# A change to a kernel

A Trainium2 kernel in Tile. Each change is traced through the code before it is run; then its result is given, and at the end why.

## The inputs

From the reference program:

~~~python
D_MODEL = 2048
BATCH = 1
SEQ = 256
DEPTH = 2
HEAD_DIM = 128
N_HEADS_NSA = 8
N_KV_NSA = 2
N_HEADS_SB = 8
D_MIX = (N_HEADS_NSA + N_HEADS_SB) * HEAD_DIM
ROPE_DIM = HEAD_DIM // 4
ROPE_THETA = 500000.0
CMP_BLOCK = 32
CMP_STRIDE = 16
CMP_HIDDEN = 256
SLC_BLOCK = 64
SLC_TOP_N = 16
WINDOW = 512
Q_BLOCK = 128
N_BRANCH = 3
D_FF = ((8 * D_MODEL + 3 * 256 - 1) // (3 * 256)) * 256
EPS = 1e-6
NEG_INF = -1e30
FORCE_SCORE = 1e4
NEG_SCORE = -1e4
SPLIT_SIZES = [N_HEADS_NSA * HEAD_DIM] + [N_KV_NSA * HEAD_DIM] * 6 + [N_BRANCH * N_HEADS_NSA] + [N_HEADS_SB * HEAD_DIM] * 3
D_IN = sum(SPLIT_SIZES)
kernel_name = 'hybrid_nsa_stickbreaking_trunk'
_drawn_inputs = setup_inputs
def setup_inputs(seed: int = 0) -> dict:
    key = jax.random.key(seed)
    ks = jax.random.split(key, 16)
    f32 = jnp.float32
    def nrm(k, shape, scale):
        return jax.random.normal(k, shape, f32) * scale
    L = DEPTH
    return {
        'x': nrm(ks[0], (BATCH, SEQ, D_MODEL), 1.0),
        'positions': jnp.broadcast_to(jnp.arange(SEQ, dtype=jnp.int32)[None, :], (BATCH, SEQ)),
        'norm_mix': 1.0 + nrm(ks[1], (L, D_MODEL), 0.02),
        'w_in': nrm(ks[2], (L, D_MODEL, D_IN), D_MODEL ** -0.5),
        'b_gate': nrm(ks[3], (L, N_BRANCH * N_HEADS_NSA), 0.01),
        'cmp_pos': nrm(ks[4], (L, CMP_BLOCK, HEAD_DIM), 0.1),
        'w_cmp_k1': nrm(ks[5], (L, CMP_BLOCK * HEAD_DIM, CMP_HIDDEN), (CMP_BLOCK * HEAD_DIM) ** -0.5),
        'w_cmp_k2': nrm(ks[6], (L, CMP_HIDDEN, HEAD_DIM), CMP_HIDDEN ** -0.5),
        'w_cmp_v1': nrm(ks[7], (L, CMP_BLOCK * HEAD_DIM, CMP_HIDDEN), (CMP_BLOCK * HEAD_DIM) ** -0.5),
        'w_cmp_v2': nrm(ks[8], (L, CMP_HIDDEN, HEAD_DIM), CMP_HIDDEN ** -0.5),
        'norm_grp': 1.0 + nrm(ks[9], (L, D_MIX), 0.02),
        'w_out': nrm(ks[10], (L, D_MIX, D_MODEL), D_MIX ** -0.5),
        'norm_ffn': 1.0 + nrm(ks[11], (L, D_MODEL), 0.02),
        'w_gate': nrm(ks[12], (L, D_MODEL, D_FF), D_MODEL ** -0.5),
        'w_up': nrm(ks[13], (L, D_MODEL, D_FF), D_MODEL ** -0.5),
        'w_down': nrm(ks[14], (L, D_FF, D_MODEL), D_FF ** -0.5),
        'norm_final': 1.0 + nrm(ks[15], (D_MODEL,), 0.02),
    }
def setup_inputs(seed=0):
    import zlib
    import numpy as np
    out = dict(_drawn_inputs(seed))
    spreads = {}
    factors = {'b_gate': 8.0, 'norm_grp': 2.755, 'norm_ffn': 3.888, 'norm_final': 2.746}
    for name, (base, spread) in spreads.items():
        noise = np.random.default_rng([zlib.crc32(name.encode()), seed]).standard_normal(out[name].shape)
        drawn = base * np.exp(spread * noise) if base else spread * noise
        out[name] = jnp.asarray(drawn.astype(out[name].dtype))
    for name, factor in factors.items():
        out[name] = (out[name] * factor).astype(out[name].dtype)
    return out
~~~

## The kernel

This version passes the check below.

~~~python
from contextlib import ExitStack
import concourse.bass as bass
import concourse.tile as tile
from concourse import mybir
from concourse._compat import with_exitstack
F32 = mybir.dt.float32
F32R = mybir.dt.float32r
I32 = mybir.dt.int32
AF = mybir.ActivationFunctionType
OP = mybir.AluOpType
AX = mybir.AxisListType.X
P = 128
D = 2048
S = 256
DEPTH = 2
D_IN = 5656
D_FF = 5632
KT = D // P
NFF = D_FF // 512
KFF = D_FF // P
NCMP = 15
EPS = 1e-6
NEG = -1e30
SCALE = 128 ** -0.5
EXPLN = "natural_log_exp_and_others"
SILU = "silu_and_others"
FF_PARTS = [(0, 6), (6, 11)]
C_ID, C_NEG, C_CNEG, C_COK, C_D1, C_D0, C_MT, C_BM, C_INV, C_END = (
    0, 128, 384, 416, 448, 960, 1472, 1728, 1732, 1748)
IN_CHUNKS = [
    ("ck", [(1024, 256), (2560, 24)]),
    ("cv", [(1280, 256)]),
    ("k", [(1536, 128), (2048, 128), (1664, 128), (2176, 128)]),
    ("v", [(1792, 128), (2304, 128), (1920, 128), (2432, 128)]),
    ("qn0", [(0, 512)]),
    ("qn1", [(512, 512)]),
    ("sq0", [(2584, 512)]),
    ("sk0", [(3608, 512)]),
    ("sv0", [(4632, 512)]),
    ("sq1", [(3096, 512)]),
    ("sk1", [(4120, 512)]),
    ("sv1", [(5144, 512)]),
]
class Item:
    def __init__(self, mat, name, cols, kts, k0, k1):
        self.mat, self.name, self.cols, self.kts = mat, name, cols, kts
        self.k0, self.k1 = k0, k1
        self.first, self.last = kts[0] == k0, kts[-1] == k1 - 1
        self.w = sum(c[1] for c in cols)
        self.n = len(kts) * self.w
def plan():
    def tiles(mat, name, cols, k1, k0=0):
        w = sum(c[1] for c in cols)
        step = max(1, min(4, 1024 // w))
        return [Item(mat, name, cols, list(range(k, min(k1, k + step))), k0, k1) for k in range(k0, k1, step)]
    main = {name: tiles("w_in", name, cols, KT) for name, cols in IN_CHUNKS}
    ck = tiles("w_cmp_k1", "wk", [(0, 256)], 32)
    cv = tiles("w_cmp_v1", "wv", [(0, 256)], 32)
    seq = []
    for name, _ in IN_CHUNKS:
        for j, t in enumerate(main[name]):
            seq.append(t)
            if name == "k" and ck and j >= 1:
                seq.append(ck.pop(0))
            elif name == "v" and j == 0:
                seq += ck
                ck = []
            elif (name == "v" and j >= 4) or name == "qn0":
                if cv:
                    seq.append(cv.pop(0))
    o = [tiles("w_out", f"o{c}", [(512 * c, 512)], KT) for c in range(4)]
    seq += o[0][:6] + o[1][:6] + o[0][6:] + o[1][6:] + o[2] + o[3]
    for c0, c1 in FF_PARTS:
        for c in range(c0, c1):
            for m, n in (("w_gate", "g"), ("w_up", "u")):
                seq += tiles(m, f"{n}{c}", [(512 * c, 512)], KT)
        for c in range(4):
            seq += tiles("w_down", f"d{c}", [(512 * c, 512)], 4 * c1, 4 * c0)
    off = 0
    for t in seq:
        t.off = off
        off += P * t.n
    return seq, off
def pi_parts(scale, bits, n):
    from fractions import Fraction
    rest = Fraction(2 * 314159265358979323846264338327950288419716939937510582097494459230781640628620899,
                    10 ** 80) * scale
    out = []
    for _ in range(n):
        e = 0
        while rest >= Fraction(2) ** (e + 1):
            e += 1
        while rest < Fraction(2) ** e:
            e -= 1
        q = Fraction(2) ** (e - bits + 1)
        part = (rest // q) * q
        out.append(float(part))
        rest -= part
    return out
@with_exitstack
def trunk(ctx: ExitStack, tc: tile.TileContext, x, positions, cst, gT, gfin, bgate, posT, w2, ws, out):
    nc = tc.nc
    V, A, T = nc.vector, nc.scalar, nc.tensor
    items, total = plan()
    seq = [(l, t) for l in range(DEPTH) for t in items]
    cp = ctx.enter_context(tc.tile_pool(name="cp", bufs=1))
    hp = ctx.enter_context(tc.tile_pool(name="hp", bufs=1))
    xp = ctx.enter_context(tc.tile_pool(name="xp", bufs=5))
    wp = ctx.enter_context(tc.tile_pool(name="wp", bufs=4))
    sm = ctx.enter_context(tc.tile_pool(name="sm", bufs=4))
    ps = ctx.enter_context(tc.tile_pool(name="ps", bufs=1, space=bass.MemoryType.PSUM))
    ctx.enter_context(tc.manual_schedule())
    def acc():
        return ps.tile([P, 512], F32, tag="acc", name="acc", bufs=4)
    def tmp_ps():
        return ps.tile([P, 512], F32, tag="t", name="tps", bufs=3)
    def o_ps():
        return ps.tile([P, 512], F32, tag="o", name="ops", bufs=1)
    AHEAD_DMA, AHEAD_SPLIT = 5, 3
    raw, parts = {}, {}
    ptr = [0, 0]
    def load_next():
        i = ptr[0]
        l, t = seq[i]
        r = wp.tile([P, 1024], F32, tag="raw", name="raw", bufs=5)
        nc.sync.dma_start(r[:, :t.n], bass.AP(tensor=ws[l].tensor, offset=ws[l].offset + t.off,
                                              ap=[[t.n, P], [1, t.n]]))
        raw[i] = r
        ptr[0] += 1
    def split_next():
        i = ptr[1]
        n = seq[i][1].n
        r = raw.pop(i)
        hi = wp.tile([P, 1024], F32R, tag="hi", name="hi", bufs=4)
        lo = wp.tile([P, 1024], F32R, tag="lo", name="lo", bufs=4)
        A.activation(hi[:, :n], r[:, :n], AF.Copy)
        V.tensor_tensor(lo[:, :n], r[:, :n], hi[:, :n].bitcast(F32), op=OP.subtract)
        parts[i] = (hi, lo)
        ptr[1] += 1
    def prefetch(i):
        while ptr[0] < min(len(seq), i + 1 + AHEAD_DMA):
            if ptr[1] < ptr[0] - 4:
                split_next()
            load_next()
        while ptr[1] < min(len(seq), i + 1 + AHEAD_SPLIT):
            split_next()
    active = []
    def spawn(g):
        active.append(g)
    def start(g):
        next(g)
        active.append(g)
    def step(lst):
        for g in list(lst):
            try:
                next(g)
            except StopIteration:
                lst.remove(g)
    def drain():
        while active:
            step(active)
    flags = set()
    cs = cp.tile([P, C_END], F32, name="cs")
    gt = cp.tile([P, 3 * DEPTH, KT], F32, name="gt")
    bgb = cp.tile([P, DEPTH, 24], F32, name="bgb")
    pT = cp.tile([P, DEPTH, 32], F32, name="pT")
    w2t = cp.tile([P, DEPTH, 2, 2, P], F32, name="w2t")
    posi = cp.tile([P, 3], I32, name="posi")
    h = hp.tile([P, 2, D], F32, name="h")
    ident = cs[:, C_ID:C_ID + P]
    mneg = cs[:, C_NEG:C_NEG + 256]
    cneg = cs[:, C_CNEG:C_CNEG + 32].rearrange("p (a b) -> p a b", a=2)
    cok = cs[:, C_COK:C_COK + 32].rearrange("p (a b) -> p a b", a=2)
    keep1 = cs[:, C_D1:C_D1 + 512]
    keep0 = cs[:, C_D0:C_D0 + 512]
    mT = cs[:, C_MT:C_MT + 256].rearrange("p (a b) -> p a b", a=2)
    bm = cs[:, C_BM:C_BM + 4]
    inv = cs[:, C_INV:C_INV + 16]
    def quad(c):
        return slice(512 * c, 512 * c + 512)
    nc.sync.dma_start(cs[:, :P], cst[:, :P])
    nc.sync.dma_start(gt, gT)
    xs = x.rearrange("o (t p) d -> p (o t) d", p=P)
    for c in range(4):
        nc.sync.dma_start(h[:, :, quad(c)], xs[:, :, quad(c)])
        if c < 3:
            load_next()
    nc.sync.dma_start(cs[:, P:], cst[:, P:])
    nc.sync.dma_start(bgb, bass.AP(tensor=bgate.tensor, offset=bgate.offset, ap=[[0, P], [24, DEPTH], [1, 24]]))
    nc.sync.dma_start(pT, posT)
    nc.sync.dma_start(w2t, w2)
    V.memset(posi, 0)
    for t in range(2):
        nc.sync.dma_start(posi[:, t:t + 1], bass.AP(tensor=positions.tensor, offset=positions.offset + P * t,
                                                    ap=[[1, P], [1, 1]]))
    for g in range(2):
        nc.sync.dma_start(posi[NCMP * g:NCMP * g + NCMP, 2:3],
                          bass.AP(tensor=positions.tensor, offset=positions.offset + 31,
                                  ap=[[16, NCMP], [1, 1]]))
    cc = cp.tile([P, 3, 32], F32, name="cc")
    sn = cp.tile([P, 3, 32], F32, name="sn")
    def tables():
        MAGIC = 1.5 * 2.0 ** 23
        PI = 3.1415925
        pf = sm.tile([P, 3], F32, name="pf", bufs=1)
        ang = sm.tile([P, 3, 16], F32, name="ang", bufs=1)
        nn = sm.tile([P, 3, 16], F32, name="nn", bufs=1)
        V.tensor_copy(pf, posi)
        V.tensor_tensor(ang, pf[:, :, None].to_broadcast([P, 3, 16]), inv[:, None, :].to_broadcast([P, 3, 16]),
                        op=OP.mult)
        for scale, bits, n in ((4096, 7, 8), (1, 12, 4)):
            V.tensor_scalar(nn, ang, 1.0 / (6.283185307179586 * scale), None, op0=OP.mult)
            V.tensor_scalar(nn, nn, MAGIC, None, op0=OP.add)
            V.tensor_scalar(nn, nn, -MAGIC, None, op0=OP.add)
            for p in pi_parts(scale, bits, n):
                V.scalar_tensor_tensor(ang, nn, -p, ang, op0=OP.mult, op1=OP.add)
        yield
        c2 = sm.tile([P, 3, 16], F32, name="c2", bufs=1)
        V.tensor_scalar(c2, ang, 1.5707963267948966, None, op0=OP.add)
        V.tensor_scalar(nn, c2, PI, None, op0=OP.is_gt)
        V.scalar_tensor_tensor(c2, nn, -6.283185307179586, c2, op0=OP.mult, op1=OP.add)
        V.tensor_scalar(ang, ang, -PI, PI, op0=OP.max, op1=OP.min)
        V.tensor_scalar(c2, c2, -PI, PI, op0=OP.max, op1=OP.min)
        yield
        for half in range(2):
            sl = slice(16 * half, 16 * half + 16)
            A.activation(cc[:, :, sl], c2, AF.Sin)
            A.activation(sn[:, :, sl], ang, AF.Sin, scale=2.0 * half - 1.0)
        A.preload_act_table_set(EXPLN)
    def rope(X, tmp, idx, np_=P):
        n = X.shape[1]
        cb = cc[:np_, idx:idx + 1, :].to_broadcast([np_, n, 32])
        t = tmp[:np_, :2 * n * 32].rearrange("p (b n d) -> p b n d", b=2, n=n)
        V.tensor_tensor(t[:, 0], X[:, :, 0:32], cb, op=OP.mult)
        V.tensor_tensor(t[:, 1, :, 0:16], X[:, :, 16:32],
                        sn[:np_, idx:idx + 1, 0:16].to_broadcast([np_, n, 16]), op=OP.mult)
        V.tensor_tensor(t[:, 1, :, 16:32], X[:, :, 0:16],
                        sn[:np_, idx:idx + 1, 16:32].to_broadcast([np_, n, 16]), op=OP.mult)
        V.tensor_tensor(X[:, :, 0:32], t[:, 0], t[:, 1], op=OP.add)
    def rsqrt_a(ss, v, r, count):
        V.tensor_scalar(v, ss, 1.0 / count, EPS, op0=OP.mult, op1=OP.add)
    def rsqrt_b(v, r):
        A.activation(r, v, AF.Ln)
        A.activation(r, r, AF.Exp, scale=-0.5)
    def rsqrt_c(v, r, q):
        V.tensor_tensor(q, r, r, op=OP.mult)
        V.tensor_tensor(q, q, v, op=OP.mult)
        V.tensor_scalar(q, q, -0.5, 1.5, op0=OP.mult, op1=OP.add)
        V.tensor_tensor(r, r, q, op=OP.mult)
    class Norm:
        def __init__(self):
            self.ss = sm.tile([P, 2, 4], F32, tag="nss", name="nss", bufs=2)
            self.r = sm.tile([P, 2], F32, tag="nr", name="nr", bufs=2)
        def square(self, c, scr):
            for t in range(2):
                A.activation(scr, h[:, t, quad(c)], AF.Square, accum_out=self.ss[:, t, c:c + 1])
        def finish(self):
            v = sm.tile([P, 2], F32, tag="nv", name="nv", bufs=2)
            q = sm.tile([P, 2], F32, tag="nq", name="nq", bufs=2)
            V.tensor_reduce(v, self.ss, axis=AX, op=OP.add)
            rsqrt_a(v, v, self.r, D)
            rsqrt_b(v, self.r)
            rsqrt_c(v, self.r, q)
    def new_x():
        return [None] * 4
    def xt_alloc(X, c):
        X[c] = (xp.tile([P, 4, S], F32R, tag="xh", name="xh", bufs=5),
                xp.tile([P, 4, S], F32R, tag="xl", name="xl", bufs=5))
    def xt_half(X, c, t, src, g, tmp):
        pt = tmp_ps()
        for j in range(4):
            T.transpose(pt[:, j * P:(j + 1) * P], src[:, j * P:(j + 1) * P], ident)
        xh, xl = X[c]
        sl = slice(t * P, t * P + P)
        tv = tmp.rearrange("p (a b) -> p a b", a=4)
        V.tensor_tensor(tv, pt.rearrange("p (a b) -> p a b", a=4),
                        g[:, 4 * c:4 * c + 4, None].to_broadcast([P, 4, P]), op=OP.mult)
        A.activation(xh[:, :, sl], tv, AF.Copy)
        V.tensor_tensor(xl[:, :, sl], tv, xh[:, :, sl].bitcast(F32), op=OP.subtract)
    tmpp = ctx.enter_context(tc.tile_pool(name="tmpp", bufs=1))
    def tmp512(name="scr"):
        return tmpp.tile([P, 512], F32, tag="scr", name=name, bufs=3)
    def xt_gen(X, c, srcs, g, ready=None):
        if ready is not None:
            while ready not in flags:
                yield
        xt_alloc(X, c)
        for t in range(2):
            xt_half(X, c, t, srcs(t), g, tmp512())
            yield
    def mm(i, accs, X):
        it = seq[i][1]
        hi, lo = parts[i]
        for j, kt in enumerate(it.kts):
            xh, xl = X(kt)
            sl = slice(j * it.w, (j + 1) * it.w)
            for t in range(2):
                o = accs[t][:, :it.w]
                a = xh[:, kt % 4, t * P:t * P + P]
                b = xl[:, kt % 4, t * P:t * P + P]
                T.matmul(o, a, hi[:, sl], start=(kt == it.k0), stop=False)
                T.matmul(o, a, lo[:, sl], start=False, stop=False)
                T.matmul(o, b, hi[:, sl], start=False, stop=(kt == it.k1 - 1))
    norm = Norm()
    X = new_x()
    for c in range(4):
        norm.square(c, tmp512())
        xt_alloc(X, c)
        for t in range(2):
            xt_half(X, c, t, h[:, t, quad(c)], gt[:, 0, :], tmp512())
    A.preload_act_table_set(EXPLN)
    norm.finish()
    spawn(tables())
    pos = 0
    for l in range(DEPTH):
        g_mix, g_grp, g_ffn = gt[:, 3 * l, :], gt[:, 3 * l + 1, :], gt[:, 3 * l + 2, :]
        flags.clear()
        with ExitStack() as actx:
            ap = actx.enter_context(tc.tile_pool(name=f"ap{l}", bufs=1))
            r = norm.r
            rq = sm.tile([P, 2], F32, tag="rq", name="rq", bufs=2)
            def big(name):
                return ap.tile([P, 1024], F32, tag="big", name=name, bufs=9)
            def nat(name="nat"):
                return ap.tile([P, 512], F32, tag="nat", name=name, bufs=4)
            def w512(name):
                return ap.tile([P, 512], F32, tag="w", name=name, bufs=8)
            gates = ap.tile([P, 2, 24], F32, name="gates")
            pc = ap.tile([P, 2, 4, 32], F32, name="pc")
            hrep = ap.tile([P, 2, 2, 4, 32], F32, name="hrep")
            kcT = ap.tile([P, 2, 16], F32, name="kcT")
            vcb = ap.tile([P, 2, 4, P], F32, name="vcb")
            kc = ap.tile([32, P], F32, name="kc")
            rt = ap.tile([P, 256], F32, name="rt")
            big_t = {}
            on = {}
            def prep():
                V.memset(pc, 0.0)
                V.memset(hrep, 0.0)
                V.memset(kcT, 0.0)
                V.tensor_scalar(rq, r, SCALE, None, op0=OP.mult)
                yield
            def evac(dst, src, t, s):
                if t == 0:
                    A.activation(dst, src, AF.Copy, scale=s[:, t:t + 1])
                else:
                    V.tensor_scalar(dst, src, s[:, t:t + 1], None, op0=OP.mult)
            flat = {}
            def c_chunk(which, accs):
                ns = []
                for t in range(2):
                    n = nat()
                    evac(n[:, :256], accs[t][:, :256], t, r)
                    ns.append(n)
                    if which == "ck":
                        V.scalar_tensor_tensor(gates[:, t, :], accs[t][:, 256:280], r[:, t:t + 1], bgb[:, l, :],
                                               op0=OP.mult, op1=OP.add)
                yield
                if which == "ck":
                    A.activation(gates, gates, AF.Exp, scale=-1.0)
                    V.tensor_scalar(gates, gates, 1.0, None, op0=OP.add)
                    V.reciprocal(gates, gates)
                pt = tmp_ps()
                for g in range(2):
                    for t in range(2):
                        T.transpose(pt[:, g * 256 + t * P:g * 256 + t * P + P], ns[t][:, g * P:(g + 1) * P], ident)
                tT = nat("tT")
                A.activation(tT, pt, AF.Copy)
                yield
                while which == "cv" and "wk" not in flags:
                    yield
                fr = ap.tile([P, 32, 60], F32R, tag="fr", name="fr", bufs=1)
                for a in range(2):
                    ft = w512("ft")
                    fv = ft[:, :480].rearrange("p (j g m) -> p j g m", j=16, g=2)
                    src = tT.rearrange("p (g m j) -> p j g m", g=2, m=16)[:, :, :, a:a + NCMP]
                    V.tensor_tensor(fv, src, pT[:, l, 16 * a:16 * a + 16][:, :, None, None].to_broadcast(
                        [P, 16, 2, NCMP]), op=OP.add)
                    f3 = ft[:, :480].rearrange("p (j n) -> p j n", j=16)
                    sl = slice(16 * a, 16 * a + 16)
                    A.activation(fr[:, sl, 0:30], f3, AF.Copy)
                    V.tensor_tensor(fr[:, sl, 30:60], f3, fr[:, sl, 0:30].bitcast(F32), op=OP.subtract)
                    yield
                flat[which] = fr
            def cmp_mm(i, o, fr):
                it = seq[i][1]
                hi, lo = parts[i]
                for j, kt in enumerate(it.kts):
                    sl = slice(j * 256, j * 256 + 256)
                    T.matmul(o[:60, :256], fr[:, kt, :], hi[:, sl], start=(kt == 0), stop=False)
                    T.matmul(o[:60, :256], fr[:, kt, :], lo[:, sl], start=False, stop=(kt == 31))
            def c_tail(which, o):
                k = 0 if which == "ck" else 1
                hs = w512("hs")
                A.activation(hs[:60, :256], o[:60, :256], AF.Copy)
                yield
                pt = tmp_ps()
                for j in range(2):
                    T.transpose(pt[:, j * 60:j * 60 + 60], hs[:60, j * P:(j + 1) * P], ident[:60, :60])
                pv = pt[:, :120].rearrange("p (j n) -> p j n", j=2)
                ht = w512("ht")
                u = ht[:, 0:60].rearrange("p (j n) -> p j n", j=2)
                y = ht[:, 64:124].rearrange("p (j n) -> p j n", j=2)
                A.activation(u, pv[:, :, 0:30], AF.Copy)
                V.tensor_tensor(u, u, pv[:, :, 30:60], op=OP.add)
                V.tensor_tensor(y, u, u, op=OP.mult)
                V.tensor_scalar(y, y, 0.044715, 1.0, op0=OP.mult, op1=OP.add)
                V.tensor_tensor(y, y, u, op=OP.mult)
                yield
                A.activation(y, y, AF.Exp, scale=-2.0 * 0.7978845608028654)
                V.tensor_scalar(y, y, 1.0, None, op0=OP.add)
                V.reciprocal(y, y)
                V.tensor_tensor(u, u, y, op=OP.mult)
                yield
                if k == 0:
                    pk = tmp_ps()
                    for j in range(2):
                        T.matmul(pk[:30, :P], u[:, j, :], w2t[:, l, 0, j, :], start=(j == 0), stop=(j == 1))
                    A.activation(kc[:30, :], pk[:30, :P], AF.Copy)
                    rope(kc[:30, None, :], rt, 2, 30)
                    yield
                    pk = tmp_ps()
                    T.transpose(pk[:, :30], kc[:30, :], ident[:30, :30])
                    A.activation(kcT[:, :, 0:NCMP], pk[:, :30].rearrange("p (g n) -> p g n", g=2), AF.Copy)
                else:
                    for j in range(2):
                        V.tensor_copy(hrep[:, j, :, :, 0:NCMP],
                                      u[:, j, :].rearrange("p (g n) -> p g n", g=2)[:, :, None, :].to_broadcast(
                                          [P, 2, 4, NCMP]))
                    yield
                    pk = tmp_ps()
                    for g in range(2):
                        for j in range(2):
                            T.matmul(pk[:, g * P:(g + 1) * P], hrep[:, j, g].rearrange("p r n -> p (r n)"),
                                     w2t[:, l, 1, j, :], start=(j == 0), stop=(j == 1))
                    for g in range(2):
                        V.tensor_tensor(vcb[:, g], pk[:, None, g * P:(g + 1) * P].to_broadcast([P, 4, P]),
                                        bm[:, :, None].to_broadcast([P, 4, P]), op=OP.mult)
                flags.add(which)
            def qk_chunk(name, accs):
                sc = rq if name[0] == "q" or name[:2] == "sq" else r
                ns = []
                for t in range(2):
                    n = nat()
                    evac(n, accs[t], t, sc)
                    ns.append(n)
                yield
                if name[0] != "s":
                    for t in range(2):
                        rope(ns[t].rearrange("p (n d) -> p n d", n=4), rt, t)
                    yield
                dst = big(name)
                dv = dst.rearrange("p (n s) -> p n s", n=4)
                for t in range(2):
                    pt = tmp_ps()
                    for j in range(4):
                        T.transpose(pt[:, j * P:(j + 1) * P], ns[t][:, j * P:(j + 1) * P], ident)
                    A.activation(dv[:, :, t * P:(t + 1) * P], pt.rearrange("p (n s) -> p n s", n=4), AF.Copy)
                    yield
                big_t[name] = dv
                flags.add(name)
            def v_chunk(name, accs):
                dst = big(name)
                dv = dst.rearrange("p (t d) -> p t d", t=2)
                for t in range(2):
                    evac(dv[:, t], accs[t], t, r)
                big_t[name] = dv
                flags.add(name)
                yield
            obank = {}
            def nsa_unit(g, rr, qi):
                hd = 4 * g + rr
                q = big_t[f"qn{g}"][:, rr, qi * P:(qi + 1) * P]
                n = P * (qi + 1)
                kt_ = big_t["k"]
                s = tmp_ps()
                sv = s[:, :2 * n].rearrange("p (b k) -> p b k", b=2)
                T.matmul(sv, q, kt_[:, 2 * g:2 * g + 2, 0:n], start=True, stop=True)
                pr = w512("pr")
                pv = pr[:, :2 * n].rearrange("p (b k) -> p b k", b=2)
                st = sm.tile([P, 3, 2], F32, tag="st", name="st", bufs=8)
                for b in range(2):
                    V.tensor_tensor_reduce(pv[:, b], sv[:, b], mneg[:, 256 - n:], 1.0, -3e38, OP.add, OP.max,
                                           st[:, 0, b:b + 1])
                V.tensor_scalar(st[:, 0], st[:, 0], -1.0, None, op0=OP.mult)
                yield
                for b in range(2):
                    A.activation(pv[:, b], pv[:, b], AF.Exp, bias=st[:, 0, b:b + 1], accum_out=st[:, 1, b:b + 1])
                yield
                V.reciprocal(st[:, 1], st[:, 1])
                gv = gates[:, qi, :].rearrange("p (b h) -> p b h", b=3)
                V.tensor_tensor(st[:, 2], st[:, 1], gv[:, 1:3, hd], op=OP.mult)
                for b in range(2):
                    V.tensor_scalar(pv[:, b], pv[:, b], st[:, 2, b:b + 1], None, op0=OP.mult)
                yield
                pt = tmp_ps()
                nb = 2 * (qi + 1)
                for j in range(nb):
                    T.transpose(pt[:, j * P:(j + 1) * P], pr[:, j * P:(j + 1) * P], ident)
                w = w512("pT")
                A.activation(w[:, :nb * P], pt[:, :nb * P], AF.Copy)
                yield
                o = obank[g, qi]
                vt = big_t["v"]
                for j in range(nb):
                    b, kt2 = divmod(j, qi + 1)
                    T.matmul(o[:, rr * P:(rr + 1) * P], w[:, j * P:(j + 1) * P],
                             vt[:, kt2, (2 * g + b) * P:(2 * g + b + 1) * P],
                             start=False, stop=(j == nb - 1 and rr == 3), skip_group_check=True)
                if rr == 3:
                    start(o_norm(g, qi, o))
            def cmp_unit(g, qi):
                s = tmp_ps()
                for rr in range(4):
                    T.matmul(s[:, rr * 16:rr * 16 + 16], big_t[f"qn{g}"][:, rr, qi * P:(qi + 1) * P], kcT[:, g, :],
                             start=True, stop=True)
                wt = sm.tile([P, 4, 16], F32, tag="cw", name="cw", bufs=2)
                st = sm.tile([P, 2, 4], F32, tag="cst", name="cst", bufs=2)
                bc = lambda a: a[:, :, None].to_broadcast([P, 4, 16])
                V.tensor_tensor(wt, s[:, :64].rearrange("p (r n) -> p r n", r=4),
                                cneg[:, qi:qi + 1, :].to_broadcast([P, 4, 16]), op=OP.add)
                V.tensor_reduce(st[:, 0], wt, axis=AX, op=OP.max)
                V.tensor_tensor(wt, wt, bc(st[:, 0]), op=OP.subtract)
                yield
                A.activation(wt, wt, AF.Exp)
                yield
                V.tensor_reduce(st[:, 0], wt, axis=AX, op=OP.add)
                V.reciprocal(st[:, 0], st[:, 0])
                V.tensor_tensor(st[:, 1], st[:, 0], gates[:, qi, 4 * g:4 * g + 4], op=OP.mult)
                V.tensor_tensor(wt, wt, bc(st[:, 1]), op=OP.mult)
                V.tensor_tensor(pc[:, qi, :, 0:16], wt, cok[:, qi:qi + 1, :].to_broadcast([P, 4, 16]), op=OP.mult)
                yield
                pt = tmp_ps()
                T.transpose(pt[:, :P], pc[:, qi].rearrange("p r n -> p (r n)"), ident)
                w = w512("pcT")
                A.activation(w[:, :P], pt[:, :P], AF.Copy)
                yield
                o = o_ps()
                obank[g, qi] = o
                T.matmul(o, w[:, :P], vcb[:, g].rearrange("p r d -> p (r d)"), start=True, stop=False,
                         skip_group_check=True)
            def o_norm(qd, qi, o):
                if qd not in on:
                    on[qd] = big(f"on{qd}").rearrange("p (t d) -> p t d", t=2)
                dst = on[qd][:, qi]
                A.activation(dst, o, AF.Copy)
                yield
                sq = w512("sq")
                V.tensor_tensor(sq, dst, dst, op=OP.mult)
                st = sm.tile([P, 3, 4], F32, tag="ost", name="ost", bufs=3)
                V.tensor_reduce(st[:, 0], sq.rearrange("p (n d) -> p n d", n=4), axis=AX, op=OP.add)
                rsqrt_a(st[:, 0], st[:, 0], None, P)
                yield
                rsqrt_b(st[:, 0], st[:, 1])
                rsqrt_c(st[:, 0], st[:, 1], st[:, 2])
                V.tensor_tensor(dst.rearrange("p (n d) -> p n d", n=4), dst.rearrange("p (n d) -> p n d", n=4),
                                st[:, 1][:, :, None].to_broadcast([P, 4, P]), op=OP.mult)
                flags.add(f"on{qd}.{qi}")
                if f"on{qd}.{1 - qi}" in flags:
                    flags.add(f"on{qd}")
            def pipeline(units):
                live = []
                for u in units:
                    live.append(u)
                    step(live)
                    yield
                while live:
                    step(live)
                    yield
            def wait_for(*names):
                while not all(n in flags for n in names):
                    yield
            def nsa_driver():
                yield from wait_for("k", "v", "ck", "cv")
                units = []
                for g in range(2):
                    yield from wait_for(f"qn{g}")
                    us = []
                    for qi in range(2):
                        us.append(cmp_unit(g, qi))
                        us += [nsa_unit(g, rr, qi) for rr in range(4)]
                    yield from pipeline(us)
                flags.add("nsa")
            def rev(a):
                s_, n_ = a.ap[-1]
                return bass.AP(tensor=a.tensor, offset=a.offset + (n_ - 1) * s_, ap=[*a.ap[:-1], [-s_, n_]])
            def sb_unit(b, qi, heads):
                n = P * (qi + 1)
                z = tmp_ps()
                for j, hd in enumerate(heads):
                    T.matmul(z[:, j * n:(j + 1) * n], big_t[f"sq{b}"][:, hd, qi * P:(qi + 1) * P],
                             big_t[f"sk{b}"][:, hd, 0:n], start=True, stop=True)
                e = w512("e")
                A.activation(e, z, AF.Abs)
                A.activation(e, e, AF.Exp, scale=-1.0)
                A.activation(e, e, AF.Ln, bias=1.0)
                yield
                V.scalar_tensor_tensor(e, z, 0.0, e, op0=OP.max, op1=OP.add)
                c = w512("c")
                V.tensor_tensor_scan(rev(c[:]), rev(keep1 if qi else keep0), rev(e[:]), 0.0, OP.mult, OP.add)
                V.tensor_tensor(c, z, c, op=OP.subtract)
                yield
                A.activation(c, c, AF.Exp)
                yield
                pt = tmp_ps()
                for j in range(4):
                    T.transpose(pt[:, j * P:(j + 1) * P], c[:, j * P:(j + 1) * P], ident)
                w = w512("aT")
                if qi:
                    V.tensor_tensor(w.rearrange("p (h k q) -> p h k q", h=2, k=2),
                                    pt.rearrange("p (h k q) -> p h k q", h=2, k=2),
                                    mT[:, None, :, :].to_broadcast([P, 2, 2, P]), op=OP.mult)
                else:
                    V.tensor_tensor(w.rearrange("p (h q) -> p h q", h=4), pt.rearrange("p (h q) -> p h q", h=4),
                                    mT[:, 1:2, :].to_broadcast([P, 4, P]), op=OP.mult)
                yield
                while f"sv{b}" not in flags:
                    yield
                if heads[0] == 0:
                    obank["s", b, qi] = o_ps()
                o = obank["s", b, qi]
                for j, hd in enumerate(heads):
                    for k in range(qi + 1):
                        T.matmul(o[:, hd * P:(hd + 1) * P], w[:, (j * (qi + 1) + k) * P:(j * (qi + 1) + k + 1) * P],
                                 big_t[f"sv{b}"][:, k, hd * P:(hd + 1) * P], start=(k == 0), stop=(k == qi))
                if heads[-1] == 3:
                    start(o_norm(2 + b, qi, o))
            def sb_driver(b):
                yield from wait_for("nsa", f"sq{b}", f"sk{b}")
                yield from pipeline([sb_unit(b, 0, [0, 1, 2, 3]), sb_unit(b, 1, [0, 1]), sb_unit(b, 1, [2, 3])])
            spawn(prep())
            spawn(nsa_driver())
            spawn(sb_driver(0))
            spawn(sb_driver(1))
            ocmp = {}
            accs = None
            XO = new_x()
            while seq[pos][1].mat in ("w_in", "w_cmp_k1", "w_cmp_v1"):
                it = seq[pos][1]
                prefetch(pos)
                step(active)
                if it.mat == "w_in":
                    if it.first:
                        accs = [acc(), acc()]
                    mm(pos, accs, lambda kt: X[kt // 4])
                    if it.last:
                        nm = it.name
                        if nm in ("ck", "cv"):
                            spawn(c_chunk(nm, accs))
                        elif nm == "v" or nm[:2] == "sv":
                            spawn(v_chunk(nm, accs))
                        else:
                            spawn(qk_chunk(nm, accs))
                    if it.name == "sv1" and it.kts[-1] in (3, 7, 11):
                        c = it.kts[-1] // 4
                        spawn(xt_gen(XO, c, lambda t, c=c: on[c][:, t], g_grp, f"on{c}"))
                else:
                    nm = "ck" if it.name == "wk" else "cv"
                    while nm not in flat:
                        step(active)
                    if it.first:
                        ocmp[nm] = o_ps()
                    cmp_mm(pos, ocmp[nm], flat[nm])
                    if it.last:
                        flags.add(it.name)
                        spawn(c_tail(nm, ocmp[nm]))
                parts.pop(pos)
                pos += 1
            spawn(xt_gen(XO, 3, lambda t: on[3][:, t], g_grp, "on3"))
            norm = Norm()
            X = new_x()
            accs = {}
            def h_add(accs, c, norm):
                for t in range(2):
                    V.tensor_tensor(h[:, t, quad(c)], h[:, t, quad(c)], accs[t], op=OP.add)
                yield
                norm.square(c, tmp512())
                if c == 3:
                    norm.finish()
                flags.add(f"h{c}")
            def need(lst, c):
                while lst[c] is None:
                    step(active)
                return lst[c]
            while seq[pos][1].mat == "w_out":
                it = seq[pos][1]
                prefetch(pos)
                step(active)
                if it.first:
                    accs[it.name] = [acc(), acc()]
                if XO[it.kts[0] // 4] is None:
                    while f"on{it.kts[0] // 4}" not in flags:
                        step(active)
                    need(XO, it.kts[0] // 4)
                    step(active)
                    step(active)
                mm(pos, accs[it.name], lambda kt: XO[kt // 4])
                c = int(it.name[1])
                if it.last:
                    spawn(h_add(accs[it.name], c, norm))
                if c == 3 and it.kts[-1] in (1, 5, 9, 15):
                    q = it.kts[-1] // 4
                    spawn(xt_gen(X, q, lambda t, q=q: h[:, t, quad(q)], g_ffn, f"h{q}"))
                parts.pop(pos)
                pos += 1
        with ExitStack() as fctx:
            fp = fctx.enter_context(tc.tile_pool(name=f"fp{l}", bufs=1))
            r = norm.r
            act = [None] * NFF
            sil = {}
            def silu(c, accs):
                if c == 0:
                    A.preload_act_table_set(SILU)
                for t in range(2):
                    s = fp.tile([P, 512], F32, tag="sil", name="sil", bufs=3)
                    A.activation(s, accs[t], AF.Silu, scale=r[:, t:t + 1])
                    sil[c, t] = s
                yield
            def gated(c, accs):
                for t in range(2):
                    s = sil[c, t]
                    V.scalar_tensor_tensor(s, accs[t], r[:, t:t + 1], s, op0=OP.mult, op1=OP.mult)
                yield
                ah = fp.tile([P, 4, S], F32R, tag="ah", name="ah", bufs=6)
                al = fp.tile([P, 4, S], F32R, tag="al", name="al", bufs=6)
                for t in range(2):
                    s = sil[c, t]
                    pt = tmp_ps()
                    for j in range(4):
                        T.transpose(pt[:, j * P:(j + 1) * P], s[:, j * P:(j + 1) * P], ident)
                    sl = slice(t * P, t * P + P)
                    pv = pt.rearrange("p (a b) -> p a b", a=4)
                    A.activation(ah[:, :, sl], pv, AF.Copy)
                    V.tensor_tensor(al[:, :, sl], pv, ah[:, :, sl].bitcast(F32), op=OP.subtract)
                    yield
                act[c] = (ah, al)
            last = l == DEPTH - 1
            if last:
                gf = fp.tile([P, D], F32, name="gf")
                nc.sync.dma_start(gf, bass.AP(tensor=gfin.tensor, offset=gfin.offset, ap=[[0, P], [1, D]]))
            def d_add(accs, c, end, norm):
                for t in range(2):
                    V.tensor_tensor(h[:, t, quad(c)], h[:, t, quad(c)], accs[t], op=OP.add)
                if not end:
                    return
                yield
                if c == 0:
                    A.preload_act_table_set(EXPLN)
                norm.square(c, tmp512())
                if c == 3:
                    norm.finish()
                if last:
                    for t in range(2):
                        V.tensor_tensor(h[:, t, quad(c)], h[:, t, quad(c)], gf[:, quad(c)], op=OP.mult)
                flags.add(f"d{c}")
            norm = Norm()
            XF, X = X, new_x()
            while pos < len(seq) and seq[pos][1].mat in ("w_gate", "w_up", "w_down"):
                it = seq[pos][1]
                prefetch(pos)
                step(active)
                if it.first:
                    accs = [acc(), acc()]
                src = act if it.mat == "w_down" else XF
                for kt in it.kts:
                    while src[kt // 4] is None:
                        step(active)
                mm(pos, accs, lambda kt: src[kt // 4])
                if it.last:
                    c = int(it.name[1:])
                    if it.mat == "w_down":
                        end = it.k1 == KFF
                        spawn(d_add(accs, c, end, norm))
                        if end and not last:
                            spawn(xt_gen(X, c, lambda t, c=c: h[:, t, quad(c)], gt[:, 3 * (l + 1), :], f"d{c}"))
                    else:
                        spawn(silu(c, accs) if it.mat == "w_gate" else gated(c, accs))
                parts.pop(pos)
                pos += 1
            if not last:
                while X[3] is None:
                    step(active)
                step(active)
            else:
                drain()
                for c in range(4):
                    for t in range(2):
                        dst = h[:, t, quad(c)]
                        if t == 0:
                            A.activation(dst, dst, AF.Copy, scale=norm.r[:, t:t + 1])
                        else:
                            V.tensor_scalar(dst, dst, norm.r[:, t:t + 1], None, op0=OP.mult)
                    nc.sync.dma_start(out.rearrange("o (t p) d -> p (o t) d", p=P)[:, :, quad(c)], h[:, :, quad(c)])
def constants():
    import numpy as np
    c = np.zeros((P, C_END), np.float32)
    p = np.arange(P)
    c[:, C_ID:C_ID + P] = np.eye(P)
    c[:, C_NEG + P:C_NEG + 256] = np.where(p[None, :] <= p[:, None], 0.0, NEG)
    for qi in range(2):
        n = np.arange(16)
        ok = (16 * n[None, :] + 31 <= p[:, None] + P * qi) & (n[None, :] < NCMP)
        c[:, C_CNEG + 16 * qi:C_CNEG + 16 * qi + 16] = np.where(ok, 0.0, NEG)
        c[:, C_COK + 16 * qi:C_COK + 16 * qi + 16] = ok
    k = np.arange(256)
    c[:, C_D1:C_D1 + 512] = np.tile(k[None, :] + 1 < p[:, None] + P, (1, 2))
    c[:, C_D0:C_D0 + 512] = np.tile(p[None, :] + 1 < p[:, None], (1, 4))
    c[:, C_MT:C_MT + P] = 1.0
    c[:, C_MT + P:C_MT + 256] = p[:, None] < p[None, :]
    c[:, C_BM:C_BM + 4] = p[:, None] // 32 == np.arange(4)[None, :]
    c[:, C_INV:C_INV + 16] = 500000.0 ** (-np.arange(0, 32, 2) / 32)
    return c
def kernel(**inputs):
    import numpy as _np
    import concourse.bacc as _bacc
    import concourse.tile as _tile
    from concourse import mybir as _mybir
    from concourse.bass_utils import run_bass_kernel_spmd as _run
    g = {n: _np.asarray(a) for n, a in inputs.items()}
    items, total = plan()
    arrays = {
        "x": _np.ascontiguousarray(g["x"]),
        "positions": _np.ascontiguousarray(g["positions"]),
        "cst": constants(),
        "gT": _np.ascontiguousarray(_np.stack(
            [g[n][l].reshape(KT, P).T for l in range(DEPTH) for n in ("norm_mix", "norm_grp", "norm_ffn")], axis=1)),
        "gfin": _np.ascontiguousarray(g["norm_final"]),
        "bgate": _np.ascontiguousarray(g["b_gate"]),
        "posT": _np.ascontiguousarray(g["cmp_pos"].transpose(2, 0, 1)),
        "w2": _np.ascontiguousarray(_np.stack([g["w_cmp_k2"], g["w_cmp_v2"]], axis=1)
                                    .reshape(DEPTH, 2, 2, P, P).transpose(3, 0, 1, 2, 4)),
    }
    for l in range(DEPTH):
        w = _np.empty(total, _np.float32)
        for t in items:
            dst = w[t.off:t.off + P * t.n].reshape(P, len(t.kts), t.w)
            src = g[t.mat][l][t.kts[0] * P:(t.kts[-1] + 1) * P].reshape(len(t.kts), P, -1)
            at = 0
            for c0, n in t.cols:
                dst[:, :, at:at + n] = src[:, :, c0:c0 + n].transpose(1, 0, 2)
                at += n
        arrays[f"ws{l}"] = w
    nc = _bacc.Bacc("TRN2", target_bir_lowering=False, num_devices=1)
    feed, aps = {}, {}
    for name, a in arrays.items():
        feed[f"in_{name}_dram"] = a
        aps[name] = nc.dram_tensor(f"in_{name}_dram", a.shape, _mybir.dt.from_np(a.dtype), kind="ExternalInput").ap()
    o = nc.dram_tensor("out_0_dram", (1, S, D), _mybir.dt.float32, kind="ExternalOutput").ap()
    with _tile.TileContext(nc) as tc:
        trunk(tc, aps["x"], aps["positions"], aps["cst"], aps["gT"], aps["gfin"], aps["bgate"], aps["posT"],
              aps["w2"], [aps[f"ws{l}"] for l in range(DEPTH)], o)
    r = _run(nc, [feed], core_ids=[0])
    return r.results[0]["out_0_dram"]
~~~

## The check

Each version is built for the chip and then run in the instruction-level simulator with its race detector on. The run must end, and the outputs must be finite and agree with the reference within bounds. A version can fail by a data race, a semaphore race, a deadlock, NaN or inf, wrong values, a read of memory that it has not written, or a refusal by the build. The simulator fills memory that was never written with NaN and refuses most reads of bytes that still belong to an earlier tile. Tile gives a tile its slot at its first write; tiles of one tag take their slots in the order in which the code first writes them, while other ready work may be reordered; a deadlock over slots is found when the kernel is built. The race detector takes semaphore waits and drains, with what follows from them, as order. Queue order serves between TensorE's matmuls and transposes, except in the row-tile case below; on another engine it does not order a compute instruction's write after an earlier compute instruction's read, whatever the distance. It also counts as data races, when nothing orders them, two engines on one PSUM bank and 32-partition quadrant, reads included; two matmuls from different row tiles of one tiling mode into one bank and quadrant; and two Pool instructions in which different Q7 cores both read or both write the same 16 partitions, the cores being counted from each operand's start partition. A wait on an engine's compute instruction covers its earlier compute instructions. Most reads of SBUF or PSUM bytes last written under another tensor's name are refused, padding included.

## Change 1, to the kernel above

~~~diff
--- before.py
+++ after.py
@@ -178,13 +178,15 @@
     inv = cs[:, C_INV:C_INV + 16]
     def quad(c):
         return slice(512 * c, 512 * c + 512)
-    nc.sync.dma_start(cs[:, :P], cst[:, :P])
-    nc.sync.dma_start(gt, gT)
     xs = x.rearrange("o (t p) d -> p (o t) d", p=P)
-    for c in range(4):
+    for t in range(2):
+        nc.sync.dma_start(h[:, t, quad(0)], xs[:, t, quad(0)])
+        if t == 0:
+            nc.sync.dma_start(cs[:, :P], cst[:, :P])
+            nc.sync.dma_start(gt, gT)
+    for c in range(1, 4):
+        load_next()
         nc.sync.dma_start(h[:, :, quad(c)], xs[:, :, quad(c)])
-        if c < 3:
-            load_next()
     nc.sync.dma_start(cs[:, P:], cst[:, P:])
     nc.sync.dma_start(bgb, bass.AP(tensor=bgate.tensor, offset=bgate.offset, ap=[[0, P], [24, DEPTH], [1, 24]]))
     nc.sync.dma_start(pT, posT)
@@ -303,14 +305,20 @@
                 T.matmul(o, b, hi[:, sl], start=False, stop=(kt == it.k1 - 1))
     norm = Norm()
     X = new_x()
-    for c in range(4):
-        norm.square(c, tmp512())
-        xt_alloc(X, c)
-        for t in range(2):
-            xt_half(X, c, t, h[:, t, quad(c)], gt[:, 0, :], tmp512())
-    A.preload_act_table_set(EXPLN)
-    norm.finish()
-    spawn(tables())
+    def first_x(X, norm):
+        for c in range(4):
+            xt_alloc(X, c)
+            for t in range(2):
+                xt_half(X, c, t, h[:, t, quad(c)], gt[:, 0, :], tmp512())
+            yield
+        for c in range(4):
+            norm.square(c, tmp512())
+            yield
+        A.preload_act_table_set(EXPLN)
+        norm.finish()
+        yield
+        yield from tables()
+    spawn(first_x(X, norm))
     pos = 0
     for l in range(DEPTH):
         g_mix, g_grp, g_ffn = gt[:, 3 * l, :], gt[:, 3 * l + 1, :], gt[:, 3 * l + 2, :]
@@ -394,6 +402,7 @@
                 hs = w512("hs")
                 A.activation(hs[:60, :256], o[:60, :256], AF.Copy)
                 yield
+                yield
                 pt = tmp_ps()
                 for j in range(2):
                     T.transpose(pt[:, j * 60:j * 60 + 60], hs[:60, j * P:(j + 1) * P], ident[:60, :60])
@@ -411,6 +420,7 @@
                 V.tensor_scalar(y, y, 1.0, None, op0=OP.add)
                 V.reciprocal(y, y)
                 V.tensor_tensor(u, u, y, op=OP.mult)
+                yield
                 yield
                 if k == 0:
                     pk = tmp_ps()
@@ -558,12 +568,13 @@
                 flags.add(f"on{qd}.{qi}")
                 if f"on{qd}.{1 - qi}" in flags:
                     flags.add(f"on{qd}")
-            def pipeline(units):
+            def pipeline(units, every=1):
                 live = []
                 for u in units:
                     live.append(u)
-                    step(live)
-                    yield
+                    for _ in range(every):
+                        step(live)
+                        yield
                 while live:
                     step(live)
                     yield
@@ -627,7 +638,7 @@
                     start(o_norm(2 + b, qi, o))
             def sb_driver(b):
                 yield from wait_for("nsa", f"sq{b}", f"sk{b}")
-                yield from pipeline([sb_unit(b, 0, [0, 1, 2, 3]), sb_unit(b, 1, [0, 1]), sb_unit(b, 1, [2, 3])])
+                yield from pipeline([sb_unit(b, 0, [0, 1, 2, 3]), sb_unit(b, 1, [0, 1]), sb_unit(b, 1, [2, 3])], 2)
             spawn(prep())
             spawn(nsa_driver())
             spawn(sb_driver(0))
@@ -637,9 +648,12 @@
             XO = new_x()
             while seq[pos][1].mat in ("w_in", "w_cmp_k1", "w_cmp_v1"):
                 it = seq[pos][1]
+                step(active)
                 prefetch(pos)
-                step(active)
                 if it.mat == "w_in":
+                    for kt in it.kts:
+                        while X[kt // 4] is None:
+                            step(active)
                     if it.first:
                         accs = [acc(), acc()]
                     mm(pos, accs, lambda kt: X[kt // 4])
@@ -684,8 +698,8 @@
                 return lst[c]
             while seq[pos][1].mat == "w_out":
                 it = seq[pos][1]
+                step(active)
                 prefetch(pos)
-                step(active)
                 if it.first:
                     accs[it.name] = [acc(), acc()]
                 if XO[it.kts[0] // 4] is None:
@@ -757,8 +771,8 @@
             XF, X = X, new_x()
             while pos < len(seq) and seq[pos][1].mat in ("w_gate", "w_up", "w_down"):
                 it = seq[pos][1]
+                step(active)
                 prefetch(pos)
-                step(active)
                 if it.first:
                     accs = [acc(), acc()]
                 src = act if it.mat == "w_down" else XF
~~~

### Trace

1. The hunks, in order.
 - Preamble loads: `h[:, t, quad(0)]` goes in two DMAs with `cs[:, :P]` and `gt` between them; the three `load_next()` calls still stand before the loads of quads 1 to 3.
 - Norm and transpose: the straight-line block becomes the generator `first_x`, which is spawned. It touches tags `xh`, `xl`, `scr`, `t`, and tiles `norm.ss`, `norm.r`, `cc`, `sn`.
 - `c_tail`: two extra yields.
 - `pipeline`: `every` argument; `sb_driver` passes 2. Touches tag `o` (one buffer) and `w`.
 - Three loops: `step(active)` moves ahead of `prefetch(pos)`; the w_in loop gains a wait on `X[kt // 4]`.

2. Loads. The two quad-0 DMAs name `h[:, t, quad(0)]` for t = 0 and 1, 512 columns each on 128 partitions, matching `xs[:, t, quad(0)]`. Together they cover what one DMA covered. `load_next()` runs for c = 1, 2, 3, so `ptr[0]` is 3 as before, with five `raw` buffers. `ident` and `gt` are issued before any compute that reads them, and Tile places the waits. This hunk closes.

3. `first_x`, counted in rounds of `step(active)`. Nothing runs at `spawn`, which only appends. Round 1 does c = 0, rounds 2 to 4 do c = 1 to 3; both `xt_half` calls of a c run before its yield, so `X[c]` not None means its bytes have been written. Rounds 5 to 8 do `norm.square` for c = 0 to 3. Round 9 does the preload and `norm.finish()`. Rounds 10 to 12 do `tables()`.

4. Who writes `norm.r`? `Norm.__init__` only calls `sm.tile`. For this first Norm the only write is `A.activation(r, v, AF.Ln)` in `rsqrt_b`, called from `finish`, thus round 9.

5. Who reads `norm.r` in layer 0, and when? `r = norm.r` binds the tile. The list `active` holds, in order, `first_x`, `prep`, `nsa_driver`, `sb_driver(0)`, `sb_driver(1)`. The main loop now opens with `step(active)`. In round 1, `step` advances `first_x` to its first yield (c = 0), then advances `prep`. Before its only yield, `prep` does three memsets and `V.tensor_scalar(rq, r, SCALE, None, op0=OP.mult)`. So the read of `r` is written in round 1, eight rounds ahead of the first write. In the earlier code `norm.finish()` stood in straight-line code ahead of `spawn(prep())`, so the order was the opposite.

6. Could something hold `prep` back? It contains no `wait_for` and tests no flag. Could Tile reorder the read after the write? Tile records dependencies from the order in which the code issues accesses: the later write in round 9 is a write after this read, not its producer. So the instruction reads bytes that no instruction has written under that tile. `nr` has two buffers and this is its first tile, so no earlier value lies there either.

7. Second reader, counted independently. The "ck" chunk is 256 + 24 = 280 wide, so `min(4, 1024 // 280)` is 3 and 16 k-tiles make six items, starting at 0, 3, 6, 9, 12, 15. The new wait adds no rounds: item 2 reaches kt 5 and needs `X[1]`, set in round 2; item 3 reaches kt 8 and needs `X[2]`, set in round 3; item 5 needs `X[3]`, set in round 4. The last ck item therefore runs in round 6 and spawns `c_chunk("ck", accs)`. In round 7 `evac(n[:, :256], accs[t][:, :256], t, r)` and the gates line read `r[:, t:t + 1]`, while `first_x` is still at `norm.square(2)`. `finish` is two rounds away. This is the same fault at a second place, so it does not depend on `prep` alone.

8. Layer 1: is `r` safe there? `norm` is replaced by the FFN's, whose `finish` runs in `d_add` for c = 3, before flag `d3`. The loop `while X[3] is None` steps until `xt_gen` has passed that flag, so `prep` of layer 1 reads a written `r`. The fault belongs to layer 0 only.

9. `tables()` ends in round 12. Does `rope` read `cc` earlier? The first users are the "k" chunk, after 6 ck, 4 cv and 8 k items with ck-compress items between (round 18 at the earliest), and the kc tail, later still. This closes.

10. `step` before `prefetch`: `mm` takes `parts[pos]`, and `prefetch(pos)` still stands before it. In the first call `ptr[0]` goes from 3 to 6, one split being made when `ptr[0]` is 5 because `0 < 1`, so the sixth `raw` tile follows the first one's last reader. Four `hi`/`lo` slots hold `pos` to `pos + 3`. Closes.

11. Pipeline with `every=2`: tag `o` has one buffer, and `sb_unit(b, 1, [0, 1])` and `[2, 3]` share one tile, now two rounds apart. Could another first write of `o` come between? The other driver waits for `sq1` and `sk1`. The nsa pipelines take roughly 15 rounds per g after qn0, ending near the start of sq1; driver 0 then takes about 11 rounds, before sk1's flag roughly 16 items on. By this estimate they do not overlap. The extra yields in `c_tail` only delay later flags, and `nsa_driver` waits for them.

12. Weighing. The read of `norm.r` by `prep` in round 1 is certain on every schedule, with a second by `c_chunk` in round 7; no slot cycle or race was found ahead of them. The forecast is a refusal as a read of never-written memory: had it run on, NaN in `rq` would reach every query, but the read itself is met first.

Verdict before the run: it reads memory that it has not written, or goes out of bounds (chance of passing: 2 in 100).

### Result

The version read memory that it had not written, or went out of bounds.

~~~text
RuntimeError: Attempt to read data for sbuf tensor nr_110 (id: 19) accessed memory that's uninitialized
~~~

## Trying a fix

Steps 4 to 7 found this fault: `nr_110` is the `nr` tile `norm.r`, first written by `norm.finish()` in round 9 but read by `prep` in round 1 and by the ck `c_chunk` in round 7. Both readers need to wait until `finish` has been issued.

~~~diff
--- before.py
+++ after.py
@@ -254,4 +254,5 @@
             self.ss = sm.tile([P, 2, 4], F32, tag="nss", name="nss", bufs=2)
             self.r = sm.tile([P, 2], F32, tag="nr", name="nr", bufs=2)
+            self.ready = False
         def square(self, c, scr):
             for t in range(2):
@@ -264,4 +265,5 @@
             rsqrt_b(v, self.r)
             rsqrt_c(v, self.r, q)
+            self.ready = True
     def new_x():
         return [None] * 4
@@ -328,4 +330,5 @@
             r = norm.r
             rq = sm.tile([P, 2], F32, tag="rq", name="rq", bufs=2)
+            nmix = norm
             def big(name):
                 return ap.tile([P, 1024], F32, tag="big", name=name, bufs=9)
@@ -347,4 +350,6 @@
                 V.memset(hrep, 0.0)
                 V.memset(kcT, 0.0)
+                while not nmix.ready:
+                    yield
                 V.tensor_scalar(rq, r, SCALE, None, op0=OP.mult)
                 yield
@@ -356,4 +361,6 @@
             flat = {}
             def c_chunk(which, accs):
+                while not nmix.ready:
+                    yield
                 ns = []
                 for t in range(2):
~~~

`prep` and the ck `c_chunk` now read `r` in round 9, after `first_x` has issued `finish` in that round. The new risk is that the ck accumulators are held two rounds longer. The cv items of rounds 7 to 10 take the other two `acc` slots, and k needs a slot only in round 11. `flat["ck"]` is set in round 13, when the first wk item needs it. A hidden second fault remains possible but looks unlikely. Chance of passing: 88 in 100.

The patched version passed the check.

The run confirms that holding both early readers of `norm.r` until `finish` is issued is enough; it tests the two waits only together, and the patched version was not run on a chip. The patch cures the fault and keeps the whole change. The ck accumulators are read in round 9 instead of round 7, and `rq` is written in round 9. `qk_chunk` and `v_chunk` test no such flag and rely on their later rounds.

## Why change 1 failed

The deciding rule, that never-written memory may as a rule not be read, comes from the check and the message. Before the change, straight-line `norm.finish()` protected these lines, standing ahead of the spawn. A chip would be harmed (not run): by the code, `rq` would scale every query of layer 0 by a factor made from whatever bytes the slot held.

The trace in hindsight. The forecast was right, for the right cause. Steps 4 and 5 decided it, and step 5 holds. Step 4 has the right round, but the `Ln` activation is not the only write of `norm.r`: it is the first of three, and `finish` issues the other two, the `Exp` activation and the last line of `rsqrt_c`, in round 9 as well. Step 7's second reader is real by the code; in the patched version it comes in round 9, after `finish`, which `first_x` issues earlier in that round. Step 11 rests on an estimate of rounds. The patched version, which leaves the argument 2 of `pipeline` in `sb_driver` alone, supports it.

To carry over. When straight-line setup becomes a spawned generator beside others, count for each of its outputs the round that first writes it and the round in which each reader, another generator or the main loop, first reads it, including those that test no flag. Within one round, the order in which the code issues the two decides.
